# A change to a kernel

A Trainium2 kernel in raw Bass. Each change is traced through the code before it is run; then its result is given, and at the end why.

## The inputs

From the reference program:

~~~python
D_MODEL = 1024
BATCH = 1
SEQ = 512
DEPTH = 2
CHUNK = 64
HGRN_BLOCK = 16
SB_BLOCK = 128
N_EVEN = (DEPTH + 1) // 2
N_ODD = DEPTH // 2
A_HEADS = 4
A_DK = 128
A_DV = 128
A_QK = A_HEADS * A_DK
A_V = A_HEADS * A_DV
B_HEADS = 4
B_HD = 128
B_WIDTH = B_HEADS * B_HD
P_EVEN = 2 * A_QK + 2 * A_V + 3 * B_WIDTH
MIX_EVEN = A_V + B_WIDTH
C_HEADS = 8
C_DQK = 64
C_DV = 128
C_QK = C_HEADS * C_DQK
C_V = C_HEADS * C_DV
C_CONV = 4
P_ODD = 2 * C_QK + 2 * C_V + 2 * C_HEADS
FFN_DIM = 2816
FFN_CONV = 3
EPS = 1e-6
DEPTH_2 = 1
HEAD_DIM = 64
N_HEADS = D_MODEL // HEAD_DIM
N_HEADS_A = N_HEADS // 2
N_HEADS_B = N_HEADS - N_HEADS_A
DILATED_CONFIGS = ((128, 1), (512, 4), (2048, 16))
BLOCK = 128
KV_RANK = D_MODEL // 8
IDX_HEADS = 8
IDX_DIM = 64
IDX_SCALE = (IDX_HEADS * IDX_DIM) ** -0.5
TOPK_MAX = 256
D_FF = -(-8 * D_MODEL // (3 * 256)) * 256
D_IN = sum(SPLITS)
_drawn_inputs = setup_inputs
def setup_inputs(seed=0):
    out = dict(first_inputs(seed))
    for name, value in second_inputs(seed + 1).items():
        if name != "x":
            out[name + "_2"] = value
    return out
def setup_inputs(seed=0):
    import zlib
    import numpy as np
    out = dict(_drawn_inputs(seed))
    spreads = {}
    factors = {'norm_mix_g': 4.187,
     'norm_ffn_g': 4.337,
     'hgrn_norm_g': 7.382,
     'odd_conv_b': 7.48,
     'odd_norm_g': 8.0,
     'ffn_conv_b': 5.152,
     'b_ada_2': 3.361,
     'g_attn_2': 3.771,
     'kv_norm_g_2': 8.0,
     'g_ffn_2': 8.0,
     'g_final_2': 2.791}
    for name, (base, spread) in spreads.items():
        noise = np.random.default_rng([zlib.crc32(name.encode()), seed]).standard_normal(out[name].shape)
        drawn = base * np.exp(spread * noise) if base else spread * noise
        out[name] = jnp.asarray(drawn.astype(out[name].dtype))
    for name, factor in factors.items():
        out[name] = (out[name] * factor).astype(out[name].dtype)
    return out
~~~

## The kernel

This version passes the check below. Parts that the changes do not touch are left out, as marked.

~~~python
from contextlib import ExitStack
import numpy as np
import concourse.bass as bass
from concourse import mybir
F32 = mybir.dt.float32
F32R = mybir.dt.float32r
U8 = mybir.dt.uint8
ALU = mybir.AluOpType
ACT = mybir.ActivationFunctionType
ds = bass.ds
P = 128
D = 1024
T = 512
KT = D // P
NTB = T // P
FF = 2816
FT = FF // P
# ... lines 18 to 26 left out
COLS = [("ada_b", 144), ("norm_mix_g", 16), ("norm_ffn_g", 16), ("hgrn_g", 4),
        ("oconv_w", 32), ("oconv_b", 8), ("onorm_g", 8), ("fconv_w", 132), ("fconv_b", 44),
        ("final_g", 8), ("g_attn", 8), ("kv_g", 1), ("g_ffn", 8), ("g_final", 8), ("eps", 1), ("gate_b", 2)]
COL = {}
# ... lines 31 to 37 left out
          ("attn_in", 16, (5, 5, 3, 3)), ("attn_out", 8, (2, 2, 2, 2)), ("ffn2", 44, (11, 11, 11, 11)),
          ("down2", 24, (2, 2, 2, 2))]
N0, G0 = {}, {}
NCHUNK = 0
_g = (1, 1, 1, 1)
for _name, _n, _u in PHASES:
    N0[_name], G0[_name] = NCHUNK, _g
    NCHUNK += _n
    _g = tuple(a + b for a, b in zip(_g, _u))
ADA_EARLY = 16
ADA_SLOTS = 4
WARM = (1, 1, 2, 14)
DOWN = (8, 8, 6)
OFF_I = [0, 512, 1024, 896]
OFF_J = [896, 1024, 512, 0]
BANK_I = [(0, 0), (1, 0), (2, 0), (1, 384)]
BANK_J = [(1, 384), (2, 0), (1, 0), (0, 0)]
def slopes():
    s = 2.0 ** (-8.0 * (np.arange(N_HEADS, dtype=np.float32) + 1.0) / N_HEADS)
    return [float(v) for v in s[0::2]], [float(v) for v in s[1::2]]
SLOPE_A, SLOPE_B = slopes()
PAIR_J = [[(1, 384), (2, 0), (1, 0), (0, 0)], [(4, 384), (2, 256), (4, 0), (3, 0)]]
SCORE_ORDER = [(0, 3), (1, 3), (0, 1), (1, 2), (0, 2), (1, 1), (0, 0), (1, 0)]
PIECES = [((0, 0, 0),), ((0, 1, 0), (0, 3, 384)), ((1, 0, 0),), ((1, 1, 0), (1, 3, 384)), ((0, 2, 0), (1, 2, 256))]
IDX_SCALE = 512.0 ** -0.5
GW = 40
HALF = T // 2
PAIR = 40
# ... lines 66 to 71 stand in the diff
         ("neg", 128), ("zero", 128), ("dist", 512), ("logmult", 512), ("sel", 1024), ("selcol", 64)]
CST = {}
NCONST = 0
for _name, _n in CONST:
    CST[_name] = NCONST
    NCONST += _n
NMASK = 11
def constants():
    p = np.arange(128)[:, None]
    f = np.arange(128)[None, :]
    c = np.zeros((128, NCONST), np.float32)
    c[:, CST["ident"]:][:, :128] = (p == f)
    c[:, CST["ones"]:][:, :128] = 1.0
    c[:, CST["neg_incl"]:][:, :128] = -(p >= f).astype(np.float32)
    c[:, CST["neg_ones"]:][:, :128] = -1.0
    c[:, CST["after"]:][:, :128] = (f > p)
    c[:, CST["neg"]:][:, :128] = NEG
    u = np.arange(512)[None, :]
    dist = p + 384 - u
    c[:, CST["dist"]:][:, :512] = dist
    mult = (dist >= 0) * ((dist <= 128).astype(int) + (dist % 4 == 0) + (dist % 16 == 0))
    c[:, CST["logmult"]:][:, :512] = np.where(mult > 0, np.log(np.maximum(mult, 1)), NEG)
    for h in range(8):
        c[:, CST["selcol"] + 9 * h] = 1.0
        c[h, CST["sel"] + 128 * h:CST["sel"] + 128 * h + 128] = 1.0
        c[32 + h, CST["sel"] + 128 * h:CST["sel"] + 128 * h + 128] = 1.0
    m = np.zeros((128, NMASK, 128), np.float32)
    x = (p ^ f) * (f > p)
# ... lines 100 to 118 left out
def build(nc, x_in, wstream, adastream, c_in, cols_in, const_in, mask_in, gatew_in, wuk_in, wuv_in, out):
    with ExitStack() as ctx:
# ... lines 121 to 124 left out
        X = sb("x_res", [P, KT, T])
# ... lines 126 to 136 left out
        sqt = sb("sq_tile", [P, 2, T])
# ... lines 138 to 144 left out
        M = [ctx.enter_context(nc.psum_tensor(f"mix{i}", [P, T], F32)) for i in range(4)]
        normps = M[2]
        rstdps = M[3]
        def const(name, n=128, rows=P):
            return cst[0:rows, CST[name]:CST[name] + n]
        def col(name, i=0, n=1):
            return cols[:, ds(COL[name] + i, n)]
# ... lines 152 to 251 left out
        bc_half = sem("rstd_bcast_half")
# ... lines 253 to 258 left out
        rstd_bc = sem("rstd_bcast")
# ... lines 260 to 268 left out
        out_done = sem("out_done")
        S = {}
        def sig(name):
            if name not in S:
                S[name] = sem(name)
            return S[name]
# ... lines 275 to 280 left out
        def _(sp):
            for m in range(2):
                sp.dma_start(X[:, 2 * m:2 * m + 2, :], x_in[:, 2 * m:2 * m + 2, :]).then_inc(x_loaded[m], 16)
            def ada(a, slot):
                sp.wait_ge(ada_used, a - ADA_SLOTS + 1)
                sp.dma_start(ada_raw[:, slot, :], adastream[ds(a, 1)].rearrange("a p n -> p (a n)")).then_inc(ada_loaded[slot], 16)
            def weights(n, slot, wait):
                if wait:
                    sp.wait_ge(w_split, n - RAW + 1)
                sp.dma_start(raw[:, slot, :], wstream[ds(n, 1)].rearrange("a p n -> p (a n)")).then_inc(raw_loaded[slot], 16)
            early(sp, 0)
            for n in range(RAW):
                weights(n, n, False)
            early(sp, 1)
            early(sp, 2)
            for n in range(RAW, 2 * RAW):
                weights(n, n % RAW, True)
                early(sp, n + 1)
            for k in range(5, KT):
                early(sp, k)
            def ahead(begin, end, group):
                with sp.Fori(begin, end) as b:
                    for u in range(4):
                        weights(4 * b + 2 * RAW + u, u % RAW, True)
                        if group is not None:
                            ada(4 * b + 4 * (group - begin) + u, u % ADA_SLOTS)
            ahead(0, 2, 4)
            ahead(2, 3, None)
            ahead(3, 4, 6)
            ahead(4, 5, None)
            ahead(5, 7, 7)
            for u in range(2):
                weights(32 + u, u % RAW, True)
                ada(36 + 2 * u, (36 + 2 * u) % ADA_SLOTS)
                ada(37 + 2 * u, (37 + 2 * u) % ADA_SLOTS)
            for u in range(2, 8):
                weights(32 + u, u % RAW, True)
            ahead(9, 24, 10)
            ahead(24, 34, None)
            sp.wait_ge(h_ready, KT * 5)
            ahead(34, 45, 25)
            first = 4 * 45 + 2 * RAW
            with sp.Fori(0, (NCHUNK - first) // 4) as b:
                for u in range(4):
# ... lines 325 to 332 stand in the diff
        def _(pool):
            def split_at(n, it, u, wait):
                s = u % SPL
                pool.wait_ge(raw_loaded[u % RAW], 16 * (4 // RAW) * it + 16 * (u // RAW) + 16)
                if wait:
                    pool.wait_ge(pe_done, n - SPL + 1)
                    pool.tensor_tensor(pgate[:], pgate[:], pgate[:], ALU.mult)
                pool.tensor_scalar(whi[s][:], raw[:, u % RAW, :], 1.0, 0.0, ALU.mult, ALU.add).then_inc(w_hi_done, 1)
                pool.wait_ge(w_hi_done, n + 1)
                pool.tensor_tensor(wlo[s][:], raw[:, u % RAW, :], whi[s][:].bitcast(F32), ALU.subtract).then_inc(w_split, 1)
            pool.memset(pgate[:], 0.0).then_inc(sig("pool_gate"), 1)
            pool.wait_ge(sig("pool_gate"), 1)
            for u in range(4):
                split_at(u, 0, u, u >= SPL)
            with pool.Fori(1, NCHUNK // 4) as b:
                for u in range(4):
# ... lines 349 to 354 stand in the diff
                pe.matmul(out_ap, w_h, r_h, start=first, stop=False)
                pe.matmul(out_ap, w_h, r_l, start=False, stop=False)
                return pe.matmul(out_ap, w_l, r_h, start=False, stop=last)
            def tile_chunk(n, s, bank, uses):
                pe.wait_ge(w_split, n + 1)
                pe.wait_ge(gfree[bank], uses)
                for k in range(KT):
                    mm = three(G[bank][:], whi[s][:, k * P:(k + 1) * P], wlo[s][:, k * P:(k + 1) * P],
                               Hhi[:, k, :], Hlo[:, k, :], k == 0, k == KT - 1)
                mm.then_inc(pe_done, 1)
            def token_body(n, s0, uses, between=None):
                for u in range(4):
                    if u and between is not None:
                        between(u)
                    s = (s0 + u) % SPL
                    pe.wait_ge(w_split, n + u + 1)
                    for j in range(NTB):
                        if u == 0:
                            pe.wait_ge(gfree[j], uses[j])
                        for kk in range(2):
                            k = 2 * u + kk
                            a, b = Hhi[:, k, j * P:(j + 1) * P], Hlo[:, k, j * P:(j + 1) * P]
                            wh, wl = whi[s][:, kk * T:(kk + 1) * T], wlo[s][:, kk * T:(kk + 1) * T]
                            pe.matmul(G[j][:], a, wh, start=(k == 0), stop=False)
                            pe.matmul(G[j][:], a, wl, start=False, stop=False)
                            mm = pe.matmul(G[j][:], b, wh, start=False, stop=(k == KT - 1))
                    mm.then_inc(pe_done, 1)
            def first_tiles(phase, fill, count=2, before={}):
# ... lines 383 to 405 left out
            def tiles(phase, bodies, done=0, wide=2):
                if done == 0 and phase in FILL:
# ... lines 408 to 413 left out
                if bodies > first:
                    with pe.Fori(first, bodies) as i:
                        for u in range(4):
                            tile_chunk(4 * i + N0[phase] + 4 * done + u, (N0[phase] + u) % SPL, u, i + G0[phase][u] + done)
# ... lines 418 to 434 left out
            def keep_warm(n, bank=M[0]):
                for _ in range(n):
                    pe.matmul(bank[:, 0:256], const("ones"), cst[:, 0:256], start=True, stop=True)
            borders = [0]
            def partial_sums(c0, tile, first, last, blocks=range(NTB)):
                for j in blocks:
                    mm = pe.matmul(normps[:, c0 + j:c0 + j + 1], tile[:, j * P:(j + 1) * P], const("ones")[:, 0:1],
                                   start=first and j == 0, stop=last, skip_group_check=True)
                return mm
            def norm_scale(r):
                borders[0] += 1
                pe.wait_ge(sq_added, KT * r + KT - 1)
                partial_sums(0, sqacc, True, False)
                c0, last = 0, sqt[:, 1, :]
                if r == 4:
                    pe.wait_ge(gsq_added, KT)
                    c0, last = 8, work[:, 1, :]
                    partial_sums(c0, work[:, 2, :], False, False)
                keep_warm(WARM[0])
                pe.wait_ge(sq_half, borders[0])
                partial_sums(c0, last, False, True, (0, 1))
                if r == 4:
                    pe.wait_ge(gsq_ready, KT)
                else:
                    pe.wait_ge(sq_ready, KT * (r + 1))
                partial_sums(c0, last, False, True, (2, 3)).then_inc(norm_sum, 1)
                keep_warm(WARM[1])
            def token_rows(ps, c0, blocks=range(NTB)):
                for j in blocks:
                    mm = pe.matmul(ps[:, j * P:(j + 1) * P], rst[:, c0 + j:c0 + j + 1].broadcast_to([P, P]), const("ident"),
                                   start=True, stop=True)
                return mm
            def bcast(ps, count, c0=0):
                pe.wait_ge(rstd_ready, count)
                token_rows(ps, c0).then_inc(rstd_bc, 1)
            bc = [0]
            def norm(r):
                norm_scale(r)
# ... lines 473 to 479 stand in the diff
                    partial_sums(0, sqt[:, 1, :], False, True).then_inc(norm_sum, 1)
                elif r != 6:
                    keep_warm(WARM[2], M[1])
            pe.wait_ge(sig("ones_set"), 1)
            for _ in range(WARM[3]):
                pe.matmul(M[0][:, 0:256], sqacc[:, 0:P], sqacc[:, 0:256], start=True, stop=True)
            pe.wait_ge(sq_added, KT - 1)
            for j in range(NTB):
                mm = pe.matmul(normps[:, j:j + 1], XN[:, 0, j * P:(j + 1) * P], sqacc[:, 0:1], start=j == 0, stop=True, skip_group_check=True)
            mm.then_inc(norm_sum, 1)
            pe.wait_ge(const_in_sem, 16)
            bc[0] += 1
            bcast(rstdps, bc[0])
            keep_warm(4)
            def stick_z(h):
                if h == 0:
                    for u in (2, 3):
                        pe.wait_ge(gfree[u], G0["even_out"][u])
                    pe.wait_ge(sig("lvl_copied"), 26)
                if h == 1:
                    pe.wait_ge(sig("hgrn_y"), 4)
                if h == 3:
                    pe.wait_ge(sig("stick_evict"), 1)
                for u in range(2):
                    pe.wait_ge(gfree[u], G0["even_in"][u] + (6 + h if h < 2 else 9))
                def product(f, i):
                    return pe.matmul(stick_bank(f, i), PT[:, 4 + f, i * P:(i + 1) * P], PT[:, f, i * P:T],
                                     start=not (i == 3 or (f == 2 and i == 2)), stop=True, skip_group_check=True)
# ... lines 508 to 515 left out
            def stick_r(h, tiles_, done):
# ... lines 517 to 526 left out
                if done:
                    mm.then_inc(sig(done), 1)
# ... lines 529 to 580 left out
            def scan_squares(h):
# ... lines 582 to 584 left out
                for j in range(NTB):
                    mm = pe.matmul(M[1][:, 4 * h + j:4 * h + j + 1], sqt[:, h % 2, j * P:(j + 1) * P], const("ones")[:, 0:1], start=True, stop=True)
                mm.then_inc(sig("hgrn_ss"), 1)
            def scan_spread(h):
# ... lines 589 to 593 left out
                token_rows(M[h % 3], 4 * h).then_inc(sig("hgrn_bc"), 1)
# ... lines 595 to 697 left out
            def msquares(h):
                pe.matmul(M[0][0:8, :], head_row(h), sqt[:, h % 2, :], start=False, stop=True, tile_position=(0, 0),
# ... lines 700 to 777 left out
            def index_logits(h):
# ... lines 779 to 783 left out
                if h == 1:
                    pe.wait_ge(sig("wi_ready"), 1)
                    pe.wait_ge(sig("x_normed"), KT)
# ... lines 787 to 801 left out
            for j in range(NTB):
                mm = pe.matmul(normps[:, j:j + 1], sqt[:, 0, j * P:(j + 1) * P], const("ones")[:, 0:1], start=True, stop=True)
# ... lines 804 to 809 left out
            bcast(rstdps, bc[0])
# ... lines 811 to 898 left out
        def _(dve):
# ... lines 900 to 914 left out
            def residual(n, m, bank, gate):
                dve.wait_ge(pe_done, n + 1)
                dve.scalar_tensor_tensor(out=X[:, ds(m, 1), :].rearrange("p a t -> p (a t)"), in0=G[bank][:], scalar=modv[:, ds(gate + m, 1)],
                                         in1=X[:, ds(m, 1), :].rearrange("p a t -> p (a t)"), op0=ALU.mult, op1=ALU.add).then_inc(gfree[bank], 1)
            def last_residual(n, m, bank, gate):
                dve.wait_ge(pe_done, n + 1)
                for half, done in ((slice(0, HALF), last_half), (slice(HALF, T), gfree[bank])):
                    dve.scalar_tensor_tensor(out=X[:, m, half], in0=G[bank][:, half], scalar=modv[:, gate + m:gate + m + 1],
                                             in1=X[:, m, half], op0=ALU.mult, op1=ALU.add).then_inc(done, 1)
            def inverse_rms(n, src):
                dve.wait_ge(rms_ready, src)
                return dve.reciprocal(rst[:, 0:n], rms[:, 0:n])
            def ready(ins):
                ins.then_inc(rstd_ready, 1)
                inverses_done[0] += 1
            def spread():
                diags[0] += 1
                dve.wait_ge(rstd_bc, diags[0])
            rms_n = [0]
            borders = [0]
            def border_inverses(c0):
                borders[0] += 1
                rms_n[0] += 1
                dve.wait_ge(rms_ready, rms_n[0])
                ready(dve.reciprocal(rst[:, c0:c0 + 4], rms[:, c0:c0 + 4]))
                dve.wait_ge(bc_half, borders[0])
            def norm(r, fill, g, shift_scale, first_gain=None):
# ... lines 942 to 947 left out
                border_inverses(0 if first_gain is None else 8)
                def scaled(k, part=slice(0, T), done=t_ready, bank=rstdps):
                    dve.scalar_tensor_tensor(out=work[:, k % 4, part], in0=X[:, k, part], scalar=a[:, k:k + 1], in1=bank[:, part],
                                             op0=ALU.mult, op1=ALU.mult).then_inc(done, 1)
# ... lines 952 to 956 left out
                scaled(0, slice(0, HALF), t_half, M[0])
                spread()
                scaled(0, slice(HALF, T))
# ... lines 960 to 964 left out
                if first_gain is not None:
                    rms_n[0] += 1
                    ready(inverse_rms(4, rms_n[0]))
            for bank in range(4):
                dve.memset(rms[:, bank:bank + 1], 0.0).then_inc(gfree[bank], 1)
# ... lines 970 to 972 left out
            def first_modulation(k):
                dve.wait_ge(ada_first[k], 16)
                for u, m in ((0, k), (1, KT + k)):
                    product_sum(ada_early[:, 2 * k + u, :], C1, col("ada_b", m), modv[:, m:m + 1])
                dve.wait_ge(ada_used, 2 * k + 2)
                dve.scalar_tensor_tensor(out=acol[:, k:k + 1], in0=modv[:, KT + k:KT + k + 1], scalar=1.0,
                                         in1=col("norm_mix_g", k), op0=ALU.add, op1=ALU.mult).then_inc(sig("first_gain"), 1)
# ... lines 980 to 982 left out
            def first_scaled(k):
                dve.tensor_tensor(XN[:, k, :], X[:, k, :], rstdps[:], ALU.mult).then_inc(sig("first_scaled"), 1)
# ... lines 985 to 992 left out
            rms_n[0] += 1
            ready(inverse_rms(4, rms_n[0]))
# ... lines 995 to 1011 left out
            def stick_p(h):
# ... lines 1013 to 1015 left out
                for b, (part, bank) in enumerate(stick_parts(h)):
                    if h == 2 and b == 2:
                        dve.wait_ge(sig("stick_abs"), 1)
                    ins = dve.scalar_tensor_tensor(out=PP[h % 2][:, part], in0=bank, scalar=0.0, in1=E1[h % 3][:, part],
                                                   op0=ALU.max, op1=ALU.add)
                link(ins)
                for i in range(NTB):
                    o = slice(OFF_I[i], OFF_I[i] + P)
                    ins = dve.tensor_tensor(PP[h % 2][:, o], PP[h % 2][:, o], const("after"), ALU.mult)
# ... lines 1025 to 1085 left out
            for h in range(4):
                dve.wait_ge(sig("hgrn_bc"), h + 1)
                dve.scalar_tensor_tensor(out=PT[:, 8 + h, :], in0=PT[:, 8 + h, :], scalar=col("hgrn_g", h), in1=M[h % 3][:],
                                         op0=ALU.mult, op1=ALU.mult).then_inc(sig("hgrn_y"), 1)
            stick_mask(0)
            dve.wait_ge(sig("hgrn_y"), 4)
            for h in range(4):
                dve.tensor_tensor(PT[:, 8 + h, :], PT[:, 8 + h, :], PT[:, 16 + h, :], ALU.mult).then_inc(sig("mix_out"), 1)
            early_ada(7, 1)
            stick_p(1)
            early_ada(8, 0)
            def stick_low(k, src):
                dve.wait_ge(hhi_ready, KT * 1 + k + 1)
                dve.tensor_tensor(Hlo[:, k, :], src, Hhi[:, k, :].bitcast(F32), ALU.subtract).then_inc(h_ready, 1)
            stick_p(2)
            stick_p(3)
            stick_mask(1)
            stick_low(0, PT[:, 8, :])
            stick_low(1, PT[:, 9, :])
            stick_mask(2)
            stick_low(2, PT[:, 10, :])
            stick_low(3, PT[:, 11, :])
            stick_low(4, PT[:, 0, :])
            stick_low(5, SETS[1][0][:])
            stick_mask(3)
            stick_low(6, SETS[2][0][:])
            early_ada(8, 1)
            stick_low(7, SETS[3][0][:])
            early_ada(9, 0)
# ... lines 1115 to 1128 stand in the diff
                dve.wait_ge(mod_added, gate // 4 - 1)
                for m in range(KT - 1):
                    residual(N0[phase] + m, m, m % 4, gate)
                    add_square_prev(r, m)
                last_residual(N0[phase] + KT - 1, KT - 1, 3, gate)
            def add_square_prev(r, m):
                dve.wait_ge(sq_ready, KT * r + m + 1)
                dve.wait_ge(sq_added, KT * r + m)
                dve.tensor_tensor(sqacc[:], sqacc[:], sqt[:, m % 2, :], ALU.add).then_inc(sq_added, 1)
            def clear_squares():
                dve.memset(sqacc[:], 0.0).then_inc(sq_added, 1)
            clear_squares()
            residual_tiles("even_out", 1, 16)
            norm(1, 2, col("norm_ffn_g", 0, 8), (24, 32))
            def ffn(phase, f, conv, group=None, turn=0, c=None, groups=11):
                def bodies(begin, end, ada):
                    with dve.Fori(begin, end) as i:
                        for jj in range(2):
                            if ada:
                                ada_chunks(i + group, i + turn, (2 * jj, 2 * jj + 1), c)
                            y = work[:, jj, :]
                            if conv is not None:
                                dve.wait_ge(y_ready, 2 * i + FT * f + jj + 1)
                                dve.scalar_tensor_tensor(out=y[:, 1:T], in0=G[2 * jj][:, 0:T - 1], scalar=cols[:, ds(2 * i + conv + FT + jj, 1)],
                                                         in1=y[:, 1:T], op0=ALU.mult, op1=ALU.add).then_inc(sig("tap"), 1)
                                dve.wait_ge(sig("tap"), 2 * i + FT * f + jj + 1)
                                dve.scalar_tensor_tensor(out=y[:, 2:T], in0=G[2 * jj][:, 0:T - 2], scalar=cols[:, ds(2 * i + conv + jj, 1)],
                                                         in1=y[:, 2:T], op0=ALU.mult, op1=ALU.add).then_inc(gfree[2 * jj], 1)
# ... lines 1157 to 1189 left out
            norm(2, 3, col("norm_mix_g", 8, 8), (48, 56))
# ... lines 1191 to 1195 left out
            with dve.Fori(0, 2) as i:
                link.inside(i, 8)
                for u in range(4):
                    y = QK[:, ds(4 * i + u, 1), :].rearrange("p a t -> p (a t)")
                    dve.wait_ge(sig("oy"), 4 * i + u + 1)
                    for tap in range(3):
                        ins = dve.scalar_tensor_tensor(out=y[:, tap + 1:T], in0=G[u][:, 0:T - 1 - tap],
# ... lines 1203 to 1259 left out
            def gated(h):
                dve.wait_ge(sig("mnum"), h + 1)
                dve.wait_ge(sig("og_out"), h + 1)
                dve.scalar_tensor_tensor(out=NUM[:, h, :], in0=NUM[:, h, :], scalar=col("onorm_g", h), in1=OG[:, h, :],
# ... lines 1264 to 1323 left out
            norm(3, 5, col("norm_ffn_g", 8, 8), (72, 80))
            ffn("ffn1", 1, COL["fconv_w"] + 66, 25, 21, C2, 11)
            down("down1", 4, 88, gain=True)
            norm(7, 6, col("g_attn", 0, 8), (96, 104), first_gain=col("final_g", 0, 8))
            normed_x(4, col("final_g", 0, 8), bank=M[1], done=True)
# ... lines 1329 to 1332 left out
            for h in range(8):
# ... lines 1334 to 1336 left out
                for j in range(NTB):
# ... lines 1338 to 1340 left out
                    else:
                        ins = dve.scalar_tensor_tensor(out=SC[:, seg(j)], in0=Z[h % 2][:, seg(j)], scalar=w, in1=SC[:, seg(j)],
# ... lines 1343 to 1345 left out
            rms_n[0] += 1
            ready(inverse_rms(4, rms_n[0]))
# ... lines 1348 to 1364 left out
            link(dve.tensor_tensor(T2[:, 5, :], T2[:, 5, :], rstdps[:], ALU.mult))
            dve.tensor_scalar(T2[:, 5, :], T2[:, 5, :], col("kv_g"), None, ALU.mult).then_inc(sig("ckv_n"), 1)
# ... lines 1367 to 1371 left out
            def bias(g):
# ... lines 1373 to 1375 left out
                else:
                    for j in range(NTB):
                        ins = dve.scalar_tensor_tensor(out=BI[:, g % 4, seg(j)], in0=DL[:, 384 - P * j:T], scalar=-SLOPE_B[g - 8],
# ... lines 1379 to 1398 left out
            def normalised(p):
# ... lines 1400 to 1402 left out
                dve.tensor_tensor(sqt[:, p % 2, :], G[2][:], rows[:], ALU.mult).then_inc(sig("att_y"), 1)
            def pair_low(k):
                dve.wait_ge(hhi_ready, KT * 7 + k + 1)
                dve.tensor_tensor(Hlo[:, k, :], sqt[:, k % 2, :], Hhi[:, k, :].bitcast(F32), ALU.subtract).then_inc(h_ready, 1)
# ... lines 1407 to 1429 left out
            norm(6, 8, col("g_ffn", 0, 8), (120, 128))
            ffn("ffn2", 2, None)
            down("down2", 6, 136)
            normed_x(7, col("g_final", 0, 8))
        @block.scalar
        def _(act):
            link = Link(act, act_step)
            nrm = [0]
            scaled = [0]
            borders = [0]
            def roots(c0, bias):
                nrm[0] += 1
                act.wait_ge(norm_sum, nrm[0])
                act.activation(rms[:, c0:c0 + 4], normps[:, c0:c0 + 4], ACT.Sqrt, bias=bias, scale=1.0 / D).then_inc(rms_ready, 1)
            def norm(r, fill, shift, table=None):
                roots(0, col("eps"))
# ... lines 1446 to 1448 left out
            def high_tiles(shift):
                act.wait_ge(t_half, borders[0])
                act.activation(Hhi[:, 0, 0:HALF], work[:, 0, 0:HALF], ACT.Identity, bias=modv[:, shift:shift + 1])
                act.wait_ge(t_ready, scaled[0] + 1)
                act.activation(Hhi[:, 0, HALF:T], work[:, 0, HALF:T], ACT.Identity, bias=modv[:, shift:shift + 1]).then_inc(hhi_ready, 1)
# ... lines 1454 to 1458 left out
            for m in range(2, 4):
                act.dma_start(X[:, 2 * m:2 * m + 2, :], x_in[:, 2 * m:2 * m + 2, :]).then_inc(x_loaded[m], 16)
# ... lines 1461 to 1464 left out
            for m in range(KT):
                if m % 2 == 0:
                    act.wait_ge(x_loaded[m // 2], 16)
                act.activation(XN[:, m, :], X[:, m, :], ACT.Square).then_inc(sq_ready, 1)
# ... lines 1469 to 1472 left out
            nrm[0] += 1
            act.wait_ge(norm_sum, nrm[0])
            act.activation(rms[:, 0:4], normps[:, 0:4], ACT.Sqrt, bias=col("eps"), scale=1.0 / D).then_inc(rms_ready, 1)
            for k in range(KT):
# ... lines 1477 to 1480 left out
                link(act.activation(work[:, k % 4, :], XN[:, k, :], ACT.Identity, scale=acol[:, k:k + 1], bias=modv[:, k:k + 1]))
                act.activation(Hhi[:, k, :], work[:, k % 4, :], ACT.Copy).then_inc(hhi_ready, 1)
            act.wait_ge(c_loaded[1], 16)
            act.activation(cact[:, 1, :], cact[:, 1, :], ACT.Silu).then_inc(cact_ready, 1)
            def empty(c, tile, scale=1.0):
                act.wait_ge(pe_done, N0["even_in"] + c + 1)
                act.activation(PT[:, tile, :], G[c % 4][:], ACT.Copy, scale=scale).then_inc(gfree[c % 4], 1)
# ... lines 1488 to 1491 left out
            act.activation(KK[:], PT[:, 12:16, :], ACT.Sigmoid, scale=-1.0)
            act.activation(PT[:, 12:16, :], PT[:, 12:16, :], ACT.Sigmoid).then_inc(sig("gates_ready"), 1)
            act.wait_ge(sig("gates_ready"), 1)
            act.activation(rms[:, 30:31], cols[:, 0:1], ACT.Copy).then_inc(sig("lvl_qk"), 1)
            act.activation(KP, KK[:], ACT.Copy).then_inc(sig("kp_init"), 1)
            def tokens(i, c):
                act.wait_ge(pe_done, N0["even_in"] + c)
                for j in range(4):
                    act.activation(VT[:, i, j, :], G[j][:], ACT.Copy).then_inc(gfree[j], 1)
            def head_tile(c):
                act.wait_ge(pe_done, N0["even_in"] + 20 + c + 1)
                act.activation(PT[:, c // 2 + 4 * (c % 2), :], G[c % 2][:], ACT.Copy, scale=1.0 if c % 2 else float(P) ** -0.5).then_inc(gfree[c % 2], 1)
            def stick_soft(h):
# ... lines 1505 to 1507 left out
                for b in (2, 0, 1):
                    part, bank = stick_parts(h)[b]
                    ins = act.activation(E1[h % 3][:, part], bank, ACT.Abs)
# ... lines 1511 to 1513 left out
                link(act.activation(E1[h % 3], E1[h % 3], ACT.Exp, scale=-1.0))
                act.activation(E1[h % 3], E1[h % 3], ACT.Ln, bias=1.0).then_inc(sig("stick_l"), 1)
            def stick_weights(h):
                act.wait_ge(sig("stick_r"), h + 1)
                for b, (part, bank) in enumerate(stick_parts(h)):
                    if h >= 2 and b == 2:
                        act.wait_ge(sig("stick_rest"), 1)
                    ins = act.activation(E1[h % 3][:, part], bank, ACT.Exp)
                ins.then_inc(sig("stick_exp"), 1)
            def between_blocks(L):
# ... lines 1524 to 1526 left out
                for h in range(4):
                    act.wait_ge(sig("lvl_mm"), (18 if L == 8 else 22) + h + 1)
                    if L == 8:
                        act.activation(AO8[:, h, :], M[h][:, 0:256], ACT.Copy).then_inc(sig("lvl_copied"), 1)
                    else:
                        act.activation(AO9[:, h, :], M[h][:], ACT.Copy).then_inc(sig("lvl_copied"), 1)
            def scan_copy(h):
# ... lines 1534 to 1536 left out
                act.activation(sqt[:, h % 2, :], M[h % 3][:], ACT.Square).then_inc(sig("hgrn_sq"), 1)
                act.activation(PT[:, 8 + h, :], M[h % 3][:], ACT.Copy).then_inc(sig("hgrn_copied"), 1)
# ... lines 1539 to 1558 left out
            act.activation(rms[:, 0:16], M[1][:, 0:16], ACT.Sqrt, bias=col("eps"), scale=1.0 / P).then_inc(sig("hgrn_rms"), 1)
# ... lines 1560 to 1564 left out
            act.activation(PT[:, 0, :], SETS[0][0][:], ACT.Copy).then_inc(sig("stick_evict"), 1)
# ... lines 1566 to 1568 left out
            def stick_high(k, src):
                act.activation(Hhi[:, k, :], src, ACT.Copy).then_inc(hhi_ready, 1)
            stick_soft(2)
            stick_soft(3)
            stick_weights(1)
            act.wait_ge(sig("mix_out"), 4)
            stick_high(0, PT[:, 8, :])
            stick_high(1, PT[:, 9, :])
            stick_weights(2)
            stick_high(2, PT[:, 10, :])
            stick_high(3, PT[:, 11, :])
            act.wait_ge(sig("stick_evict"), 1)
            stick_high(4, PT[:, 0, :])
            act.wait_ge(sig("stick_o"), 2)
            stick_high(5, SETS[1][0][:])
            stick_weights(3)
            act.wait_ge(sig("stick_o"), 3)
            stick_high(6, SETS[2][0][:])
            act.wait_ge(sig("stick_o"), 4)
            stick_high(7, SETS[3][0][:])
            def squares(r, phase, gain=None):
                act.preload_act_table(ACT.Sqrt)
                if gain is not None:
                    link(act.activation(gain, col("final_g", 0, 8), ACT.Square))
                    link(act.activation(gain, gain, ACT.Sqrt, bias=col("eps")))
                for m in range(KT - 1):
                    act.wait_ge(gfree[m % 4], m // 4 + G0[phase][m % 4] + 1)
                    act.wait_ge(sq_added, KT * r + m - 1)
                    act.activation(sqt[:, m % 2, :], X[:, m, :], ACT.Square).then_inc(sq_ready, 1)
# ... lines 1598 to 1603 stand in the diff
                if gain is not None:
                    act.wait_ge(gsq_added, m + 1)
                for half, there, count, done in ((slice(0, HALF), last_half, borders[0], sq_half),
                                                 (slice(HALF, T), gfree[3], G0[phase][3] + 2, sq_ready if gain is None else gsq_ready)):
                    act.wait_ge(there, count)
                    if gain is None:
                        act.activation(sqt[:, 1, half], X[:, m, half], ACT.Square).then_inc(done, 1)
                    else:
                        act.activation(work[:, 1, half], X[:, m, half], ACT.Square, scale=gain[:, m:m + 1]).then_inc(done, 1)
            squares(1, "even_out")
            norm(1, 2, 24, ACT.Gelu_apprx_tanh)
            def ffn(phase, f, taps, bias):
                with act.Fori(0, 11) as i:
                    for jj in range(2):
                        y = work[:, jj, :]
                        j = 2 * i + jj
                        act.wait_ge(pe_done, 4 * i + N0[phase] + 2 * jj + 1)
                        act.wait_ge(gfree[2 * jj + 1], i + G0[phase][2 * jj + 1])
                        if taps is not None:
                            act.activation(y, G[2 * jj][:], ACT.Identity, bias=cols[:, ds(j + bias, 1)],
                                           scale=cols[:, ds(j + taps + 2 * FT, 1)]).then_inc(y_ready, 1)
                            act.wait_ge(gfree[2 * jj], i + G0[phase][2 * jj] + 1)
                            act.activation(y, y, ACT.Gelu_apprx_tanh).then_inc(z_ready, 1)
                        else:
                            act.activation(y, G[2 * jj][:], ACT.Silu).then_inc(z_ready, 1)
                            act.wait_ge(z_ready, j + FT * f + 1)
                            act.activation(rms[:, 30 + jj:31 + jj], y[:, 0:1], ACT.Copy).then_inc(gfree[2 * jj], 1)
                        act.wait_ge(gfree[2 * jj + 1], i + G0[phase][2 * jj + 1] + 1)
                        act.activation(Phi[:, ds(j, 1), :].rearrange("p a t -> p (a t)"), work[:, 2 + jj, :], ACT.Copy).then_inc(phi_ready, 1)
# ... lines 1633 to 1639 left out
            with act.Fori(0, 2) as i:
                for u in range(4):
# ... lines 1642 to 1644 left out
                    act.activation(y, G[u][:], ACT.Identity, bias=cols[:, ds(c + COL["oconv_b"], 1)],
                                   scale=cols[:, ds(c + COL["oconv_w"] + 24, 1)]).then_inc(sig("oy"), 1)
# ... lines 1647 to 1652 left out
            act.activation(GF[:], M[2][32:40, :], ACT.Copy).then_inc(sig("gate_copied"), 1)
# ... lines 1654 to 1656 left out
            link(act.activation(GE[:], GE[:], ACT.Exp, scale=-1.0))
            act.activation(GE[:], GE[:], ACT.Ln, bias=1.0).then_inc(sig("gate_soft"), 1)
            act.wait_ge(sig("gate_m"), 1)
            act.activation(GE[:], GE[:], ACT.Exp, scale=-1.0).then_inc(sig("gate_scans"), 1)
            with act.Fori(0, 2) as i:
                act.wait_ge(pe_done, 4 * i + N0["odd_in"] + 12)
                for j in range(4):
                    act.activation(OV[:, j, ds(512 * i, 512)], G[j][:], ACT.Copy).then_inc(gfree[j], 1)
# ... lines 1665 to 1667 left out
            def numerators(h):
# ... lines 1669 to 1671 left out
                act.activation(sqt[:, h % 2, :], G[3][:], ACT.Square).then_inc(sig("msq"), 1)
                act.activation(NUM[:, h, :], G[3][:], ACT.Copy).then_inc(sig("mnum"), 1)
# ... lines 1674 to 1676 left out
            def early_sums():
                act.wait_ge(sig("mss"), EARLY_HEADS)
                act.wait_ge(sig("mden"), EARLY_HEADS + 1)
                act.activation(GA[:], M[0][0:8, :], ACT.Copy)
# ... lines 1681 to 1685 left out
            def early_roots():
                act.wait_ge(sig("mvar"), 1)
                act.activation(GA[0:EARLY_HEADS, :], GB[0:EARLY_HEADS, :], ACT.Sqrt, scale=1.0 / P).then_inc(sig("mrms"), 1)
            def last_roots():
                act.wait_ge(sig("mvar"), 2)
                act.activation(rst[:], floor[:], ACT.Sqrt, scale=1.0 / P).then_inc(sig("mrms"), 1)
            def head_high(h):
                act.wait_ge(sig("mixo"), h + 1)
                act.activation(Hhi[:, h, :], NUM[:, h, :], ACT.Copy).then_inc(hhi_ready, 1)
            act.wait_ge(sig("floor_cols"), 1)
            act.activation(floor[:], M[2][:, 0:32], ACT.Copy).then_inc(sig("floor_copied"), 1)
# ... lines 1697 to 1727 left out
            act.activation(sqt[:, 1, :], X[:, KT - 1, :], ACT.Square).then_inc(sq_ready, 1)
            high_tiles(96)
            roots(0, col("eps"))
            for c in range(6):
                act.wait_ge(pe_done, N0["idx_in"] + c + 1)
                if c == 5:
                    link(act.activation(sqt[:, 0, :], G[1][:], ACT.Square))
                if c == 4:
                    act.activation(T2[0:64, 4, :], G[0][0:64, :], ACT.Copy)
                    act.activation(T2[64:128, 4, :], G[0][0:64, :], ACT.Copy)
                    act.activation(wirow, G[0][64:72, :], ACT.Copy, scale=IDX_SCALE).then_inc(gfree[0], 1)
                else:
                    act.activation(T2[:, c, :], G[c % 4][:], ACT.Copy).then_inc(gfree[c % 4], 1)
            act.activation(rms[:, 30:31], cols[:, 0:1], ACT.Copy).then_inc(sig("ckv_sq"), 1)
            act.wait_ge(sig("wi_t"), 1)
            act.activation(wi[:], M[3][:, 0:32], ACT.Copy).then_inc(sig("wi_ready"), 1)
# ... lines 1744 to 1751 left out
            nrm[0] += 1
            act.wait_ge(norm_sum, nrm[0])
            act.activation(rms[:, 0:4], normps[:, 0:4], ACT.Sqrt, bias=col("eps"), scale=1.0 / P).then_inc(rms_ready, 1)
            def evict(chunk, bank, tile, scale=1.0):
                act.wait_ge(pe_done, N0["attn_in"] + chunk + 1)
                act.activation(T2[:, tile, :], G[bank][:], ACT.Copy, scale=scale).then_inc(gfree[bank], 1)
# ... lines 1758 to 1761 left out
            for u in range(4):
                act.wait_ge(sig("kb_mm"), u + 1)
                act.activation(T2[:, u, :], M[u][:], ACT.Copy).then_inc(sig("kb_copied"), 1)
            for j in range(NTB):
                act.wait_ge(sig("vb_mm"), j + 1)
                act.activation(VB[:, j, :], M[j][:], ACT.Copy).then_inc(sig("vb_copied"), 1)
            act.wait_ge(pe_done, N0["attn_in"] + 12)
            for j in range(4):
                act.activation(VA[:, j, :], G[j][:], ACT.Copy).then_inc(gfree[j], 1)
# ... lines 1771 to 1777 left out
            def copy_turned(p, pieces):
# ... lines 1779 to 1781 left out
                for c in pieces:
                    act.wait_ge(sig("att_t"), 6 * p + c + 1)
                    if c < 4:
                        dst = PS[:, c // 2, 512 * (c % 2):512 * (c % 2) + 512]
                        ins = act.activation(dst, G[c % 2][:], ACT.Copy)
                    elif c == 4:
                        ins = act.activation(PS[:, :, 1024:TRI], G[0][:].rearrange("p (a t) -> p a t", a=2), ACT.Copy)
                    else:
                        act.wait_ge(sig("att_i0"), p + 1)
                        if p >= 1:
                            act.wait_ge(sig("att_y"), p)
                        ins = act.activation(rows[:], G[1][:], ACT.Copy)
                    ins.then_inc(sig("att_c"), 1)
            def pair_high(k):
                act.wait_ge(sig("att_y"), k + 1)
                act.activation(Hhi[:, k, :], sqt[:, k % 2, :], ACT.Copy).then_inc(hhi_ready, 1)
            exps(0)
            exps(1)
            for u in range(4):
                evict(12 + u, u % 2, 6 + u, 0.125)
            for p in range(8):
                if p + 1 < 8:
                    exps(2 * p + 2)
                copy_turned(p, (0, 1))
                if p + 1 < 8:
                    exps(2 * p + 3)
                copy_turned(p, (2, 3))
                if p >= 1:
                    pair_high(p - 1)
                copy_turned(p, (4, 5))
            pair_high(7)
            squares(5, "attn_out")
            norm(5, 8, 120, ACT.Silu)
# ... lines 1815 to 1820 stand in the diff
    return w.reshape(8, 128, m, 128).transpose(2, 1, 0, 3).reshape(m, 128, 1024)
def token_chunks(w):
    g = w.shape[1] // 512
    return w.reshape(4, 2, 128, g, 512).transpose(3, 0, 2, 1, 4).reshape(4 * g, 128, 1024)
def down_chunks(w):
    t = w.reshape(FT, 128, 8, 128).transpose(2, 1, 0, 3)
    out = np.zeros((8, 3, 128, 8, 128), w.dtype)
    out[:, 0], out[:, 1], out[:, 2, :, :6] = t[:, :, 0:8], t[:, :, 8:16], t[:, :, 16:22]
    return out.reshape(24, 128, 1024)
def pair_tiles(w):
    return w.reshape(D, 2, FT, 128).transpose(0, 2, 1, 3).reshape(D, 2 * FF)
def prepare(i):
    w = i["even_w_in"][0]
    qa, fa, ia, ga, qb, kb, vb = [w[:, 512 * n:512 * n + 512] for n in range(7)]
    o = i["odd_w_in"][0]
    b = i["w_in_2"][0]
    b_qa, b_ka, b_va, b_qb = [b[:, 512 * n:512 * n + 512] for n in range(4)]
    ckv, qi, ki, wi = b[:, 2048:2176], b[:, 2176:2688], b[:, 2688:2752], b[:, 2752:2760]
    heads = [a[:, 128 * h:128 * h + 128] for h in range(4) for a in (qb, kb)]
    chunks = [tile_chunks(np.concatenate([qa, fa], 1)), token_chunks(ia), tile_chunks(ga), token_chunks(vb), tile_chunks(np.concatenate(heads, 1)),
              tile_chunks(i["even_w_out"][0]), tile_chunks(pair_tiles(i["ffn_w_in"][0])), down_chunks(i["ffn_w_out"][0]),
              tile_chunks(o[:, 0:1024]), token_chunks(o[:, 1024:2048]), tile_chunks(o[:, 2048:3072]),
              tile_chunks(i["odd_w_out"][0]), tile_chunks(pair_tiles(i["ffn_w_in"][1])), down_chunks(i["ffn_w_out"][1]),
              tile_chunks(np.concatenate([qi, ki, wi, np.zeros((D, 56), b.dtype), ckv, b_qa, b_ka], 1)), token_chunks(b_va), tile_chunks(b_qb),
              tile_chunks(i["w_out_2"][0]), tile_chunks(pair_tiles(i["w_gu_2"][0])), down_chunks(i["w_down_2"][0])]
    wstream = np.concatenate(chunks, 0)
    assert wstream.shape[0] == NCHUNK
    def ada(a):
        return a.T.reshape(48, 128, 1024)
# ... lines 1850 to 1860 left out
    put("g_attn", i["g_attn_2"]); put("kv_g", i["kv_norm_g_2"]); put("g_ffn", i["g_ffn_2"]); put("g_final", i["g_final_2"])
# ... lines 1862 to 1887 left out
~~~

## The check

Each version is built for the chip and then run in the instruction-level simulator with its race detector on. The run must end, and the outputs must be finite and agree with the reference within bounds. A version can fail by a data race, a semaphore race, a deadlock, NaN or inf, wrong values, a read of memory that it has not written, or a refusal by the build. The simulator fills memory that was never written with NaN and refuses most reads of bytes that still belong to an earlier tile.

## Change 1, to the kernel above

~~~diff
--- before.py
+++ after.py
@@ -66,6 +66,8 @@
 EARLY_HEADS = 5
 EARLY_ROUNDS = 6
 WIDE_OUT = 3
+POOL_OUT = (4, 5, 6)
+DVE_OUT = (0, 1, 2, 3, 7)
 SPREAD_BANK = (2, 1, 2, 1, 2, 3, 1, 2)
 SPREAD_AFTER = {2: 1, 3: 2, 4: 3, 6: 4, 7: 5}
 CONST = [("ident", 128), ("ones", 128), ("neg_incl", 128), ("neg_ones", 128), ("after", 128),
@@ -325,8 +327,8 @@
                     weights(4 * b + first + u, u % RAW, True)
             for u in range((NCHUNK - first) % 4):
                 weights(first + (NCHUNK - first) // 4 * 4 + u, u % RAW, True)
-            for k in range(KT):
-                sp.wait_ge(sig("x_normed"), KT + k + 1)
+            for i, k in enumerate(DVE_OUT):
+                sp.wait_ge(sig("x_normed"), KT + i + 1)
                 sp.dma_start(out[:, k, :], X[:, k, :]).then_inc(out_done, 16)
             sp.wait_ge(out_done, 16 * KT)
         @block.gpsimd
@@ -349,6 +351,9 @@
                     split_at(4 * b + u, b, u, True)
             for u in range(NCHUNK % 4):
                 split_at(NCHUNK // 4 * 4 + u, NCHUNK // 4, u, True)
+            pool.wait_ge(sig("rstd_copied"), 1)
+            for k in POOL_OUT:
+                pool.tensor_tensor(X[:, k, :], X[:, k, :], sqt[:, 0, :], ALU.mult).then_inc(sig("pool_out"), 1)
         @block.tensor
         def _(pe):
             def three(out_ap, w_h, w_l, r_h, r_l, first, last):
@@ -473,7 +478,7 @@
                 c0 = 8 if r == 4 else 0
                 bc[0] += 1
                 pe.wait_ge(rstd_ready, bc[0])
-                token_rows(M[0], c0, (0, 1)).then_inc(bc_half, 1)
+                token_rows(M[0], c0, range(NTB) if r == 6 else (0, 1)).then_inc(bc_half, 1)
                 token_rows(rstdps, c0, (2, 3, 0, 1)).then_inc(rstd_bc, 1)
                 if r == 4:
                     pe.wait_ge(sq_ready, KT * (r + 1))
@@ -1115,14 +1120,10 @@
             early_ada(9, 1)
             def normed_x(r, g, bank=rstdps, done=False):
                 if not done:
-                    border_inverses(0)
-                    dve.scalar_tensor_tensor(out=X[:, 0, 0:HALF], in0=X[:, 0, 0:HALF], scalar=g[:, 0:1], in1=M[0][:, 0:HALF],
-                                             op0=ALU.mult, op1=ALU.mult)
+                    rms_n[0] += 1
+                    ready(inverse_rms(4, rms_n[0]))
                 spread()
-                if not done:
-                    dve.scalar_tensor_tensor(out=X[:, 0, HALF:T], in0=X[:, 0, HALF:T], scalar=g[:, 0:1], in1=bank[:, HALF:T],
-                                             op0=ALU.mult, op1=ALU.mult).then_inc(sig("x_normed"), 1)
-                for k in range(0 if done else 1, KT):
+                for k in (range(KT) if done else DVE_OUT):
                     dve.scalar_tensor_tensor(out=X[:, k, :], in0=X[:, k, :], scalar=g[:, k:k + 1], in1=bank[:],
                                              op0=ALU.mult, op1=ALU.mult).then_inc(sig("x_normed"), 1)
             def residual_tiles(phase, r, gate):
@@ -1598,6 +1599,9 @@
                     if gain is not None:
                         act.wait_ge(gsq_added, m + 1)
                         act.activation(work[:, m % 2, :], X[:, m, :], ACT.Square, scale=gain[:, m:m + 1]).then_inc(gsq_ready, 1)
+                if r == 6:
+                    for k in POOL_OUT:
+                        act.activation(X[:, k, :], X[:, k, :], ACT.Copy, scale=col("g_final", k))
                 m = KT - 1
                 borders[0] += 1
                 act.wait_ge(sq_added, KT * r + m - 1)
@@ -1815,6 +1819,11 @@
             ffn("ffn2", 2, None, None)
             squares(6, "down2")
             roots(0, col("eps"))
+            act.wait_ge(bc_half, borders[0])
+            act.activation(sqt[:, 0, :], M[0][:], ACT.Copy).then_inc(sig("rstd_copied"), 1)
+            for i, k in enumerate(POOL_OUT):
+                act.wait_ge(sig("pool_out"), i + 1)
+                act.dma_start(out[:, k, :], X[:, k, :]).then_inc(out_done, 16)
     return nc
 def tile_chunks(w):
     m = w.shape[1] // 128
~~~

### Trace

1. The hunks, in order.
- Constants: `POOL_OUT = (4, 5, 6)`, `DVE_OUT = (0, 1, 2, 3, 7)`.
- SP: stores only the `DVE_OUT` tiles, waiting `x_normed >= KT + i + 1`; the final wait `out_done >= 16 * KT` stays.
- Pool: after the last `split_at`, waits `rstd_copied >= 1`, multiplies `X[:, k, :]` (k = 4, 5, 6) by `sqt[:, 0, :]`, increments `pool_out`.
- PE `norm`: for r == 6 `token_rows(M[0], ...)` writes four blocks instead of two, then `bc_half`.
- DVE `normed_x`: `border_inverses(0)` and the two half-tile products go; `inverse_rms(4, ...)` comes in; the loop covers `DVE_OUT` when not done.
- ACT `squares`: for r == 6, in-place `Copy` with `scale=col("g_final", k)` on `X[:, 4..6, :]`, no wait, no increment.
- ACT tail: waits `bc_half`, copies `M[0]` into `sqt[:, 0, :]`, increments `rstd_copied`, then issues three DMAs behind `pool_out`.

2. Counts on `x_normed` and `out_done`. `normed_x(4, ..., done=True)` gives 8 increments. The last call gives 5 more, values 9 to 13, for k = 0, 1, 2, 3, 7. SP waits 9, 10, 11, 12, 13 for the same k in the same order. `out_done` receives 5 × 16 from SP and 3 × 16 from ACT, 128 = `16 * KT`. Only the full total is waited for, and 128 cannot be met before all eight DMAs have landed.

3. The removed DVE block. `border_inverses(0)` did `borders[0] += 1`, `rms_n[0] += 1`, the `rms_ready` wait, the reciprocal of `rms[:, 0:4]`, `ready`, and `dve.wait_ge(bc_half, borders[0])`. The replacement keeps `rms_n[0] += 1`, the wait inside `inverse_rms` and `ready`. The `bc_half` wait guarded the read of `M[0]`, which DVE no longer makes in this call. DVE reads `bank` = `rstdps` after `spread()`, which waits `rstd_bc`, incremented by the last matmul into `rstdps`. No later DVE code uses `borders`.

4. `M[0]` for r == 6. Is r == 6 the last PE norm? `squares(6, "down2")` waits `sq_added` with `KT * r`, and PE `norm_scale(r)` uses the same r on `sq_added`, so the last border is r = 6; `elif r != 6` also drops `keep_warm(WARM[2], M[1])` there. The calls themselves are left out. Four blocks j = 0..3 fill columns 0:512, one 2 KiB bank, each matmul 128 columns with `start=True, stop=True`. The Trainium skill, PSUM — Partial Sum Buffer, says such a matmul clears the written-bits of the bank and not the data, so earlier blocks survive. `keep_warm(WARM[1])` writes `M[0][:, 0:256]` before these on the same engine, and matmuls complete in program order. ACT `borders[0]` rises once per `squares` call, `bc_half` once per PE `norm(r)`; `high_tiles` uses the same counter for `t_half`. The ACT wait therefore names the last increment. While ACT reads `M[0]`, PE writes `M[3]` and DVE later reads `M[3]`: different banks.

5. The copy into `sqt[:, 0, :]`. Last writer: the ACT square at m = 6 (6 % 2 = 0), `sq_ready` value 48 + 7 = 55. Last reader: `add_square_prev(6, 6)`, incrementing `sq_added` to 55. PE waits `sq_added >= KT * 6 + 7 = 55`, then `norm_sum`, `rms_ready`, `rstd_ready`, `bc_half` lead to the ACT wait. Both the old write and the old read are ordered before the copy. Pool reads SBUF only, so the ban on GpSimd touching PSUM is respected; operands are [128, 512] float32. `scale` as a [128, 1] pointer with `ACT.Copy`: the kernel's other `Copy` lines use immediate scales, pointer scales appear with `Identity` and `Square`; whether the builder accepts it is not decided by the printed lines.

6. Values. Tile k in 4..6 becomes X · g (ACT), then · rstd (Pool). If the square of that tile was taken before the scaling, the statistic is unchanged and the product matches up to rounding. That condition is tested next.

7. The new ACT writes against their ACT neighbours. Loop of `squares(6, "down2")`, `gain is None`:
- m = 4: waits `gfree[0] >= G0 + 2`, `sq_added >= 51`; reads `X[:, 4, :]`, `sq_ready` becomes 53.
- m = 5: waits `gfree[1]`, `sq_added >= 52`; reads `X[:, 5, :]`, `sq_ready` becomes 54.
- m = 6: waits `gfree[2]`, `sq_added >= 53`; reads `X[:, 6, :]`, `sq_ready` becomes 55.
`add_square_prev(6, m)` waits `sq_ready >= 49 + m` and raises `sq_added` to 49 + m (assuming `down` calls it as `residual_tiles` does; its body is left out). So `sq_added >= 53` implies the square of m = 4 completed, and the write to `X[:, 4, :]` is ordered after its read. The DVE residual writes of tiles 4, 5, 6 are covered by the `gfree` waits.
For tiles 5 and 6: is the overwrite ordered after the square's read? On `sq_added` ACT has waited only for 53; the next such wait, `sq_added >= 54`, comes after the three copies. No `sq_ready` wait and no `link` stands between `act.activation(sqt[:, 0, :], X[:, 6, :], ACT.Square)` and `act.activation(X[:, 6, :], X[:, 6, :], ACT.Copy, scale=...)`. These are write-after-read pairs on one engine. The skill gives ScalarE a strict FIFO queue, and its measured stale cases are read-after-write. Is a same-engine write-after-read without a wait present in the passing code? `act.activation(KK[:], PT[:, 12:16, :], ...)` is directly followed by the in-place `act.activation(PT[:, 12:16, :], PT[:, 12:16, :], ACT.Sigmoid)`, so that pair alone is tolerated by the check. The suspicion weakens but the skill states no guarantee.

8. The ACT writes against Pool's reads. The three copies carry no `then_inc`. Pool reads and rewrites `X[:, 4..6, :]` after `rstd_copied >= 1`, attached to a later ACT instruction. Between them on ACT lie the two half squares (`sq_half`, `sq_ready`), the `Sqrt` (`rms_ready`) and the copy. The order rests on a later instruction's increment covering earlier writes of the same engine. The kernel depends on this elsewhere: `high_tiles` writes `Hhi[:, 0, 0:HALF]` with no increment and signals `hhi_ready` only on the second half. With the FIFO queue of ScalarE, `rstd_copied` closes the read-after-write.

9. Pool's neighbours and the stores. The three Pool products touch disjoint tiles and share only a read of `sqt[:, 0, :]`; the preceding `split_at` touches `pgate`, `wlo`, `raw`, `whi`. `pool_out` values 1, 2, 3 belong to k = 4, 5, 6, and ACT waits each before its DMA. DVE no longer writes tiles 4..6 in `normed_x`. Port sharing with DVE costs time only. No cycle: Pool needs ACT's copy, which precedes ACT's `pool_out` waits.

10. Weighing. Counts match, banks are disjoint, values agree. Remaining doubts: the builder's handling of a pointer scale on `Copy`, and the unwaited overwrite of `X[:, 6, :]` after its square. The riskiest cross-engine access, Pool's read of the scaled tiles, is closed by `pool.wait_ge(sig("rstd_copied"), 1)`. The forecast is a pass.

Verdict before the run: it passes the check (chance of passing: 66 in 100).

### Result

The version passed the check.

## Why change 1 passed

A near version failed with a data race:

~~~text
PsumBankConflict: PSUM bank conflict (core 0): Activation READ(mix3) and the earlier DVE READ(mix3) both use PSUM bank 7, partitions 0-31, and nothing orders them: the earlier instruction is DVE instruction #1488 and engine Activation is only synchronized with DVE instructions through #1482.
[cut]
~~~

From that version to this one:

~~~diff
--- before.py
+++ after.py
@@ -479,5 +479,5 @@
                 bc[0] += 1
                 pe.wait_ge(rstd_ready, bc[0])
-                token_rows(M[0], c0, (0, 1)).then_inc(bc_half, 1)
+                token_rows(M[0], c0, range(NTB) if r == 6 else (0, 1)).then_inc(bc_half, 1)
                 token_rows(rstdps, c0, (2, 3, 0, 1)).then_inc(rstd_bc, 1)
                 if r == 4:
@@ -1121,12 +1121,8 @@
             def normed_x(r, g, bank=rstdps, done=False):
                 if not done:
-                    border_inverses(0)
-                    dve.scalar_tensor_tensor(out=X[:, 0, 0:HALF], in0=X[:, 0, 0:HALF], scalar=g[:, 0:1], in1=M[0][:, 0:HALF],
-                                             op0=ALU.mult, op1=ALU.mult)
+                    rms_n[0] += 1
+                    ready(inverse_rms(4, rms_n[0]))
                 spread()
-                if not done:
-                    dve.scalar_tensor_tensor(out=X[:, 0, HALF:T], in0=X[:, 0, HALF:T], scalar=g[:, 0:1], in1=bank[:, HALF:T],
-                                             op0=ALU.mult, op1=ALU.mult).then_inc(sig("x_normed"), 1)
-                for k in (range(KT) if done else DVE_OUT[1:]):
+                for k in (range(KT) if done else DVE_OUT):
                     dve.scalar_tensor_tensor(out=X[:, k, :], in0=X[:, k, :], scalar=g[:, k:k + 1], in1=bank[:],
                                              op0=ALU.mult, op1=ALU.mult).then_inc(sig("x_normed"), 1)
@@ -1824,6 +1820,6 @@
             squares(6, "down2")
             roots(0, col("eps"))
-            act.wait_ge(rstd_bc, nrm[0])
-            act.activation(sqt[:, 0, :], rstdps[:], ACT.Copy).then_inc(sig("rstd_copied"), 1)
+            act.wait_ge(bc_half, borders[0])
+            act.activation(sqt[:, 0, :], M[0][:], ACT.Copy).then_inc(sig("rstd_copied"), 1)
             for i, k in enumerate(POOL_OUT):
                 act.wait_ge(sig("pool_out"), i + 1)
~~~

The weakest place is the last norm, where ACT and DVE both need the broadcast inverse rms at the same moment. In the near version ACT ran `act.activation(sqt[:, 0, :], rstdps[:], ACT.Copy)` behind `rstd_bc`, while DVE read `bank` = `rstdps` = `M[3]` (`mix3`) behind the same semaphore. Both readers were ordered after PE, not against each other. The message says so: Activation READ(mix3) and DVE READ(mix3) on bank 7, the DVE instruction being #1488 with ACT synchronized only through #1482. The DVE read is likely a `normed_x` product.

The rule is in both the message and the Trainium skill, PSUM — Partial Sum Buffer: two engines on one bank and quadrant at once collide, reads against reads included.

This version gives each engine its own bank. `token_rows(M[0], c0, range(NTB) if r == 6 else (0, 1))` fills all 512 columns of `M[0]`, ACT copies `M[0][:]` after `act.wait_ge(bc_half, borders[0])`, and DVE keeps `M[3]` after `spread()`. Removing DVE's product on `M[0][:, 0:HALF]` is needed too: it waited on the same `bc_half` and would likely have met ACT in `M[0]` (not run). In the original kernel DVE was the only printed reader of both banks at this border. The pass says nothing about the chip; not run there.

The trace in hindsight. Step 4 decided it: ACT reads `M[0]` while PE writes and DVE reads `M[3]`; step 3 noted that DVE no longer reads `M[0]`. Step 10 ranked Pool's read as riskiest, while the near run points to the bank split.

The result settles, for this check only, that `Copy` builds with a pointer scale, that the unwaited overwrite of `X[:, 6, :]` is not flagged, and that `rstd_copied` covers the three scalings. Steps 7 and 8 closed partly on what the passing code does. Step 4 rested on left-out PE calls; steps 5 and 7 on the left-out body of `down`.

To carry over. When a change hands a PSUM result to a second engine, list every reader of that bank after the shared wait: a wait on the producer does not order ACT against DVE, and two reads of one bank and quadrant collide.
